# A change to a kernel

A Trainium2 kernel in Tile. Each change is traced through the code before it is run; then its result is given, and at the end why.

## The inputs

From the reference program:

~~~python
D_MODEL = 1024
BATCH = 1
SEQ = 2048
DEPTH = 1
CHUNK = 64
N_META = 16
N_MIXERS = 4
NORM_EPS = 1e-6
S5_GROUP = 16
S5_GROUPS = D_MODEL // S5_GROUP
S5_STATE = 64
S5_DT_MIN = 1e-3
S5_DT_MAX = 1e-1
RG_WIDTH = (4 * D_MODEL // 3) // 64 * 64
RG_BLOCKS = 16
RG_BLOCK = RG_WIDTH // RG_BLOCKS
RG_CONV = 4
RG_C = 8.0
SB_HEADS = 16
SB_HEAD_DIM = D_MODEL // SB_HEADS
SB_QBLOCK = 128
HG_HEADS = 8
HG_HEAD_DIM = D_MODEL // HG_HEADS
HG_BLOCK = math.gcd(CHUNK, N_META)
D_FF = (8 * D_MODEL // 3 + 127) // 128 * 128
FFN_CONV = 3
kernel_name = 'hybrid_streaming_encoder'
_first_inputs = setup_inputs
_narrow_inputs = setup_inputs
~~~

The reference program's inputs, by name, type and shape:

~~~text
x: float32 [1, 2048, 1024]
meta_tokens: float32 [16, 1024]
norm_mix: float32 [1, 1024]
norm_ffn: float32 [1, 1024]
s5_w_in: float32 [1, 1024, 1024]
s5_lam_re: float32 [1, 64, 64]
s5_lam_im: float32 [1, 64, 64]
s5_log_dt: float32 [1, 64]
s5_b_re: float32 [1, 64, 64, 16]
s5_b_im: float32 [1, 64, 64, 16]
s5_c_re: float32 [1, 64, 16, 64]
s5_c_im: float32 [1, 64, 16, 64]
s5_d: float32 [1, 1024]
s5_w_glu: float32 [1, 1024, 2048]
rg_w_in: float32 [0, 1024, 2688]
rg_conv_w: float32 [0, 4, 1344]
rg_conv_b: float32 [0, 1344]
rg_w_a: float32 [0, 16, 84, 84]
rg_b_a: float32 [0, 1344]
rg_w_i: float32 [0, 16, 84, 84]
rg_b_i: float32 [0, 1344]
rg_lambda: float32 [0, 1344]
rg_w_out: float32 [0, 1344, 1024]
sb_w_qkv: float32 [0, 1024, 3072]
sb_q_norm: float32 [0, 64]
sb_k_norm: float32 [0, 64]
sb_w_out: float32 [0, 1024, 1024]
hg_w_in: float32 [0, 1024, 4096]
hg_gamma: float32 [1, 1024]
hg_o_norm: float32 [0, 1024]
hg_w_out: float32 [0, 1024, 1024]
ffn_w_up: float32 [1, 1024, 5632]
ffn_conv_w: float32 [1, 3, 5632]
ffn_conv_b: float32 [1, 5632]
ffn_w_down: float32 [1, 2816, 1024]
~~~

## The kernel

This version passes the check below. Parts that the changes do not touch are left out, as marked.

~~~python
import itertools
import math
from contextlib import ExitStack
import concourse.bass as bass
import concourse.tile as tile
from concourse import mybir
from concourse.masks import make_identity
from concourse._compat import with_exitstack
F16 = mybir.dt.float16
F32 = mybir.dt.float32
AF = mybir.ActivationFunctionType
ALU = mybir.AluOpType
P = 128
D = 1024
DK = 8
T = 16
NCB = 8
G = 8
FF = 2816
NF = 22
EPS = 1e-6
WS = 16.0
YS = 0.25
GS = 64.0
AS = 1.0 / 16.0
def _split(v, bits):
    m, e = math.frexp(v)
    return math.ldexp(math.floor(m * 2.0 ** bits), e - bits)
TWO_PI = 2.0 * math.pi
# ... lines 30 to 32 left out
RND = 1.5 * 2.0 ** 23
PI_IN = 3.1415925
@with_exitstack
def tile_kernel(ctx: ExitStack, tc: tile.TileContext, x, meta, norm_mix, norm_ffn, w_in, lam_re, lam_im, log_dt,
                b_re, b_im, c_re, c_im, d_skip, w_glu, w_up, conv_w, conv_b, w_down, out):
    nc = tc.nc
    V, A, PE, PO, SY = nc.vector, nc.scalar, nc.tensor, nc.gpsimd, nc.sync
    x3 = x[0].rearrange("(k t) d -> t k d", t=T)
    o3 = out[0].rearrange("(k t) d -> t k d", t=T)
    const = ctx.enter_context(tc.tile_pool(name="const", bufs=1))
    dram = ctx.enter_context(tc.tile_pool(name="dram", bufs=1, space=bass.MemoryType.DRAM))
    ident = const.tile([P, P], F32, name="ident")
    make_identity(nc, ident)
    mhalf = const.tile([P, 1], F32, name="mhalf")
    V.memset(mhalf, -0.5)
    gains = const.tile([P, 16], F32, name="gains")
    cwt = const.tile([P, 4, 44], F32, name="cwt")
    yd = dram.tile([T, P, D], F32, name="yd")
    ymd = dram.tile([P, 2, NCB], F32, name="ymd")
    h1d = dram.tile([T, P, D], F32, name="h1d")
    hd = [dram.tile([8, 64, 28 * P], F16, name=f"hd{i}") for i in range(2)]
    wcd = dram.tile([231, P, 2, 512], F16, name="wcd")
    def rstd_of(pool, ss, n, nm):
        ms = pool.tile([P, 1], F32, tag="ms", bufs=4, name=f"ms{nm}")
        PO.tensor_scalar(ms[:n], ss[:n], 1.0 / D, EPS, op0=ALU.mult, op1=ALU.add)
        r = pool.tile([P, 1], F32, tag="rs", bufs=4, name=f"rs{nm}")
        PO.tensor_tensor(r[:n], ms[:n], mhalf[:n], op=ALU.pow)
        return r
    def mm3(ps, sh, sl, mh, ml, first, last):
        PE.matmul(out=ps, lhsT=sh, rhs=mh, start=first, stop=False)
        PE.matmul(out=ps, lhsT=sh, rhs=ml, start=False, stop=False)
        PE.matmul(out=ps, lhsT=sl, rhs=mh, start=False, stop=last)
    ctx.enter_context(tc.manual_schedule())
    psum = ctx.enter_context(tc.tile_pool(name="psum", bufs=2, space=bass.MemoryType.PSUM))
    cl = ctx.enter_context(ExitStack())
    big = cl.enter_context(tc.tile_pool(name="big", bufs=1))
    gl = cl.enter_context(tc.tile_pool(name="gl", bufs=1))
    wg, yT, gps, wg_eng = [], {}, {}, [PO]
    def alloc_wg():
        wg.extend(big.tile([P, DK, 2 * D], F16, tag=f"big{i}", name=f"wg{i}") for i in range(2))
    def split_wg(i, pool, tag, bufs):
        dk, hh = divmod(i, 2)
        cs_ = slice(D * hh, D * hh + D)
        st = pool.tile([P, D], F32, tag=tag, bufs=bufs, name=f"gst{dk}_{hh}")
        PO.dma_start(out=st, in_=w_glu[0, dk * P:(dk + 1) * P, cs_])
        yield
        if wg_eng[0] is V:
            V.tensor_scalar(wg[0][:, dk, cs_], st, GS, None, op0=ALU.mult)
            V.scalar_tensor_tensor(wg[1][:, dk, cs_], st, GS, wg[0][:, dk, cs_], op0=ALU.mult, op1=ALU.subtract)
        else:
            A.activation(st, st, AF.Copy, scale=GS)
            A.copy(wg[0][:, dk, cs_], st)
            PO.tensor_tensor(wg[1][:, dk, cs_], st, wg[0][:, dk, cs_], op=ALU.subtract)
    yts = {}
    def tile_of_step(n):
        return n // 2 + 8 * (n % 2)
    def load_y(t, tile_of, d0=0, d1=DK):
        yts[t] = tile_of("yt", [P, D], F32, f"yt{t}_{d0}")
        SY.dma_start(out=yts[t][:, 0:P * (d1 - d0)], in_=yd[tile_of_step(t), :, P * d0:P * d1])
    def prep_y(t, tile_of, d0=0, d1=DK, eng=A):
        w = P * (d1 - d0)
        if t not in yT:
            yT[t] = gl.tile([P, 2, DK, P], F16, tag="yT", bufs=2, name=f"yT_{t}")
        yt = yts.pop(t)
        yh = [tile_of("yh", [P, D], F16, f"yh{t}_{d0}_{i}") for i in range(2)]
        if eng is A:
            A.activation(yh[0][:, 0:w], yt[:, 0:w], AF.Copy, scale=YS)
        else:
            V.tensor_scalar(yh[0][:, 0:w], yt[:, 0:w], YS, None, op0=ALU.mult)
        V.scalar_tensor_tensor(yh[1][:, 0:w], yt[:, 0:w], YS, yh[0][:, 0:w], op0=ALU.mult, op1=ALU.subtract)
        for i in range(2):
            SY.dma_start_transpose(out=yT[t][:, i, d0:d1], in_=yh[i][:, 0:w])
    def glu_mm(t, d0=0, d1=DK):
        if t not in gps:
            tags = ("u", "u", "v", "v") if t % 2 == 0 else ("t", "t", "y", "y")
            gps[t] = [psum.tile([P, 512], F32, tag=tags[i], name=f"g{t}_{i}") for i in range(4)]
        for dk in range(d0, d1):
            for (a, b) in ((0, 0), (0, 1), (1, 0)):
                for o in range(4):
                    PE.matmul(out=gps[t][o], lhsT=yT[t][:, a, dk], rhs=wg[b][:, dk, 512 * o:512 * o + 512],
                              start=(dk == 0 and a + b == 0), stop=(dk == DK - 1 and a == 1))
    with ExitStack() as c2:
        ld = c2.enter_context(tc.tile_pool(name="ld", bufs=2, side="right"))
        s5 = c2.enter_context(tc.tile_pool(name="s5", bufs=1, side="right"))
        hnT = [big.tile([P, DK, T, P], F16, tag=f"big{i}", name=f"hnT{i}") for i in range(2)]
        hmT = [big.tile([P, DK, T], F16, name=f"hmT{i}") for i in range(2)]
        hl = s5.tile([P, 2, 2, D], F16, tag="yf", name="hl")
        junk = s5.tile([P, D], F32, tag="Toep", name="junk")
        xslots = {}
        def load_x(r, eng):
            if r == T:
                xt = s5.tile([P, D], F32, tag="tmp", name="xm")
            elif r < 3 or r >= 13:
                tag, bufs = (("S", 2), ("S", 2), ("Z", 1))[r if r < 3 else r - 13]
                xt = s5.tile([P, D], F32, tag=tag, bufs=bufs, name=f"xt{r}")
            else:
                if r % 2:
                    tag, bufs = (("Win", 1), ("CA", 2), ("CA", 2), ("U", 2), ("U", 2))[(r - 3) // 2]
                    xslots[r // 2] = s5.tile([P, 2, D], F32, tag=tag, bufs=bufs, name=f"xs{r}")
                xt = xslots[(r - 1) // 2 if r % 2 == 0 else r // 2][:, 1 - r % 2]
            n = P if r < T else T
            eng.dma_start(out=xt[:n], in_=x3[T - 1 - r] if r < T else meta)
            return xt
        def norm_a(r, xt):
            n = P if r < T else T
            ss = ld.tile([P, 1], F32, tag="ss", bufs=4, name=f"ss{r}")
            A.activation(junk[:n], xt[:n], AF.Square, accum_out=ss[:n])
            return rstd_of(ld, ss, n, f"a{r}")
        def norm_b(r, xt, rs):
            n = P if r < T else T
            hi, lo = hl[:n, r % 2, 0], hl[:n, r % 2, 1]
            A.activation(hi, xt[:n], AF.Copy, scale=rs[:n])
            V.scalar_tensor_tensor(lo, xt[:n], rs[:n], hi, op0=ALU.mult, op1=ALU.subtract)
            for t, s in zip(hnT if r < T else hmT, (hi, lo)):
                SY.dma_start_transpose(out=t[:, :, r, :] if r < T else t, in_=s)
        NG = NCB * G
        pre = s5.tile([P, NG, T + 1], F32, name="pre")
        pim = s5.tile([P, NG, T + 1], F32, name="pim")
        coef = s5.tile([P, 4, NG], F32, name="coef")
        asc = s5.tile([P, 7, 2, 32], F32, name="asc")
        sgn = s5.tile([P, 1], F32, name="sgn")
        eye = s5.tile([P, T], F32, name="eye")
        ddg = s5.tile([P, NCB, T], F32, name="ddg")
        def setup_load():
            gst = ld.tile([16, P], F32, tag="gst", bufs=1, name="gst")
            SY.dma_start(out=gst[0:8], in_=norm_mix[0].rearrange("(a p) -> a p", p=P))
            SY.dma_start(out=gst[8:16], in_=norm_ffn[0].rearrange("(a p) -> a p", p=P))
            return gst
        def setup(gst):
            tg = psum.tile([P, 512], F32, tag="t", name="tg")
            PE.transpose(out=tg[:, 0:16], in_=gst, identity=ident[:16, :16])
            V.tensor_scalar(gains[:, 0:8], tg[:, 0:8], WS, None, op0=ALU.mult)
            V.tensor_copy(gains[:, 8:16], tg[:, 8:16])
        def zero_kd():
            zero = ld.tile([P, 7 * T], F32, tag="zero", bufs=1, name="zero")
            V.memset(zero, 0.0)
            for i in range(2):
                SY.dma_start(out=kd[i].rearrange("h g x -> (h g) x")[:, 0:7 * T], in_=zero)
        def params():
            V.memset(sgn[0:64], 1.0)
            V.memset(sgn[64:128], -1.0)
            lst = ld.tile([64, 2, 2, 64], F32, tag="lst", bufs=1, name="lst")
# ... lines 175 to 177 left out
            ldt = ld.tile([64, 1], F32, tag="ldt", bufs=1, name="ldt")
            A.dma_start(out=ldt, in_=log_dt.rearrange("a g -> g a"))
            def tmp(nm):
                t = ld.tile([P, NG], F32, tag=f"q_{nm}", bufs=1, name=f"q_{nm}")
                return t
            ee, mag, n, s, hs, co, abm = (tmp(v) for v in ("ee", "mag", "n", "s", "hs", "co", "abm"))
            V.memset(ee, math.e)
            dt = ld.tile([64, 1], F32, tag="dt", bufs=1, name="dt")
# ... lines 186 to 188 left out
            zst = ld.tile([64, 2, 2, 64], F32, tag="zst", bufs=1, name="zst")
            V.tensor_scalar(zst, lst, dt, None, op0=ALU.mult)
            yield
            lam = ld.tile([P, 4, NG], F32, tag="lam", bufs=1, name="lam")
            tl = psum.tile([P, 4, NG], F32, tag="t", name="tl")
            for j, src in enumerate((lst, zst)):
                for i in range(2):
                    PE.transpose(out=tl[:, 2 * j + i], in_=src[:, i].rearrange("g c p -> g (c p)"),
                                 identity=ident[:64, :64])
            V.tensor_copy(lam, tl)
            lr, li, z, an = (lam[:, i] for i in range(4))
            dcol = ld.tile([P, NCB], F32, tag="dcol", bufs=1, name="dcol")
            SY.dma_start(out=dcol, in_=d_skip[0].rearrange("(cb c) -> c cb", c=P))
            yield
            for i in range(16):
                PO.tensor_tensor(mag[:, 4 * i:4 * i + 4], ee[:, 4 * i:4 * i + 4], z[:, 4 * i:4 * i + 4], op=ALU.pow)
                if i % 2:
                    yield
            V.tensor_reduce(eye, ident.rearrange("p (g h) -> p h g", h=T), axis=mybir.AxisListType.X, op=ALU.add)
            V.tensor_scalar(n, an, 1.0 / TWO_PI, RND, op0=ALU.mult, op1=ALU.add)
            V.tensor_tensor(ddg, dcol.unsqueeze(2).to_broadcast([P, NCB, T]),
# ... lines 210 to 246 left out
            while m < T:
# ... lines 248 to 251 left out
                w = [s5.tile([P, 2, NG, 8], F32, tag="wit", bufs=2, name=f"pw{m}_{i}") for i in range(2)]
# ... lines 253 to 261 left out
            ta = psum.tile([P, 512], F32, tag="t", name="ta")
# ... lines 263 to 268 left out
            for l in range(6):
                r0, i0 = asc[:, l, 0], asc[:, l, 1]
                t3 = ld.tile([P, 32], F32, tag="t3", bufs=1, name=f"t3_{l}")
                t4 = ld.tile([P, 32], F32, tag="t4", bufs=1, name=f"t4_{l}")
# ... lines 273 to 278 left out
        kd = [dram.tile([T, G, 23 * T], F32, name=f"kd{i}") for i in range(2)]
        ud = [dram.tile([T, P, P + 1], F32, name=f"ud{i}") for i in range(3)]
        wv = w_in[0].rearrange("(dk p) n -> p dk n", p=P)
        wt, U = {}, {}
        def load_win(cb):
            if 0 < cb < 3:
                st = s5.tile([P, DK, P], F32, tag="wit", bufs=2, name=f"wst{cb}")
            else:
                st = ld.tile([P, DK, P], F32, tag="wst", bufs=1, name=f"wst{cb}")
            SY.dma_start(out=st, in_=wv[:, :, cb * P:(cb + 1) * P])
            return st
        def split_win(cb, st):
            wp = ld.tile([P, 2, DK, 16, 8], F16, tag="win", bufs=3, name=f"win{cb}")
            ws = [wp[:, i] for i in range(2)]
            for dk in range(DK):
                src = st[:, dk].rearrange("p (g h) -> p h g", h=16)
                (V.tensor_scalar(ws[0][:, dk], src, gains[:, dk:dk + 1], None, op0=ALU.mult) if cb in (1, 2) else A.activation(ws[0][:, dk], src, AF.Copy, scale=gains[:, dk:dk + 1]))
                V.scalar_tensor_tensor(ws[1][:, dk], src, gains[:, dk:dk + 1], ws[0][:, dk], op0=ALU.mult,
                                       op1=ALU.subtract)
                yield
            wt[cb] = [t.rearrange("p dk h g -> p dk (h g)") for t in ws]
        um = {}
        ump = {}
        def emit_u_meta(cbs):
            ps = psum.tile([P, len(cbs), T], F32, tag="t", name=f"um{cbs[0]}")
            for i, cb in enumerate(cbs):
                wh, wl = wt[cb]
                for dk in range(DK):
                    mm3(ps[:, i], wh[:, dk], wl[:, dk], hmT[0][:, dk], hmT[1][:, dk], dk == 0, dk == DK - 1)
                ump[cb] = ps[:, i]
        def evict_u_meta(cb):
            um[cb] = s5.tile([P, T], F32, tag="um", bufs=3, name=f"ums{cb}")
            A.activation(um[cb], ump.pop(cb)[:, ::-1], AF.Copy, scale=1.0 / WS)
# ... lines 312 to 314 left out
        def emit_u(cb, q, part=None, w=1, tag=0, dks=range(DK)):
            wh, wl = wt[cb]
            if (cb, q) not in ups:
                ups[cb, q] = psum.tile([P, 4, P], F32, tag=utags[tag], name=f"u{cb}_{q}")
            ps = ups[cb, q]
            r = slice(0, 4) if part is None else slice(part, part + w)
            rr = slice(4 * q + r.start, 4 * q + r.stop)
            for dk in dks:
                mm3(ps[:, r], wh[:, dk], wl[:, dk], hnT[0][:, dk, rr], hnT[1][:, dk, rr], dk == 0, dk == DK - 1)
        def evict_u(cb, q):
            if cb not in um:
                if cb not in ump:
                    emit_u_meta([cb])
                evict_u_meta(cb)
            tag = "us" if cb > 2 or len(done) > 11 else ("us", "us", "sta", "stb")[len(done) % 4]
            us = s5.tile([P, 4, P + 1], F32, tag=tag, bufs=2 if tag == "us" else 1, name=f"us{cb}_{q}")
            PO.tensor_copy(us[:, :, 0:1], um[cb][:, 4 * q:4 * q + 4].unsqueeze(2))
            A.activation(us[:, :, 1:P + 1], ups.pop((cb, q)), AF.Copy, scale=1.0 / WS)
            SY.dma_start(out=ud[cb % 3][4 * q:4 * q + 4].rearrange("r c k -> c r k"), in_=us)
            done.add((cb, q))
        def load_u(cb):
            U[cb] = s5.tile([P, 2, G, P + 1], F32, tag="U", bufs=2, name=f"U{cb}")
            for f in range(2):
                SY.dma_start(out=U[cb][:, f], in_=ud[cb % 3][8 * f:8 * f + 8].rearrange(
                    "r (h g) k -> (r h) g k", g=G))
        Win, CA, Toep, Bb, Z, S, WI, CS, KS = {}, {}, {}, {}, {}, {}, {}, {}, {}
        def load_bc(cb, eng=PO):
            gs = slice(G * cb, G * cb + G)
            xs = []
            for i in range(2):
                t = s5.tile([P, G, T], F32, tag=f"X{i}", name=f"X{i}_{cb}")
                for c, b in enumerate((b_re, b_im) if i == 0 else (b_im, b_re)):
                    eng.dma_start(out=t[64 * c:64 * c + 64], in_=b[0, gs].rearrange("g p h -> p g h"))
                xs.append(t)
            ct = s5.tile([P, 3, 64], F32, tag="ct", name=f"ct{cb}")
            for i, cc in enumerate((c_re, c_im, c_re)):
                eng.dma_start(out=ct[:, i], in_=cc[0, gs].rearrange("g h p -> (g h) p"))
            return xs, ct
        def gen_b(cb, xs):
            gs = slice(G * cb, G * cb + G)
            cf = [coef[:, i, gs].unsqueeze(2).to_broadcast([P, G, T]) for i in range(4)]
            bb = s5.tile([P, G + 1, T], F32, tag="bb", bufs=2, name=f"bb{cb}")
            bs = s5.tile([P, G, T], F32, tag="bs", name=f"bs{cb}")
            t1 = s5.tile([P, G, T], F32, tag="bt1", name=f"bt1_{cb}")
            t2 = s5.tile([P, G, T], F32, tag="bt2", name=f"bt2_{cb}")
            V.memset(bb[:, G], 0.0)
            V.tensor_tensor(t1, xs[0], cf[0], op=ALU.mult)
            V.tensor_tensor(t2, xs[1], cf[1], op=ALU.mult)
            yield
            V.tensor_tensor(bb[:, 0:G], t1, t2, op=ALU.add)
            yield
            V.tensor_tensor(t1, xs[1], cf[2], op=ALU.mult)
            V.tensor_tensor(t2, xs[0], cf[3], op=ALU.mult)
            yield
            V.tensor_tensor(bs, t1, t2, op=ALU.subtract)
            yield
            Bb[cb] = bb
            WI[cb] = []
            sh = [P, G, 8, T]
            for f in range(2):
                wit = s5.tile([P, G, 8, T], F32, tag="wit", bufs=2, name=f"wit{cb}_{f}")
                tm = s5.tile([P, G, 8, T], F32, tag="tmp", name=f"wtm{cb}_{f}")
                ts_ = slice(8 * f, 8 * f + 8)
                V.tensor_tensor(wit, pre[:, gs, ts_].unsqueeze(3).to_broadcast(sh),
                                bb[:, 0:G].unsqueeze(2).to_broadcast(sh), op=ALU.mult)
                yield
                V.tensor_tensor(tm, pim[:, gs, ts_].unsqueeze(3).to_broadcast(sh),
                                bs.unsqueeze(2).to_broadcast(sh), op=ALU.mult)
                yield
                V.tensor_tensor(wit, wit, tm, op=ALU.add)
                WI[cb].append(wit)
                yield
        def transp(cb):
            win = s5.tile([P, 2, G, P], F32, tag="Win", name=f"Win{cb}")
            for f in range(2):
                for gq in range(2):
                    pt = psum.tile([P, 4, P], F32, tag="t", name=f"wt{cb}_{f}_{gq}")
                    for i in range(4):
                        PE.transpose(out=pt[:, i], in_=WI[cb][f][:, 4 * gq + i].rearrange("p a b -> p (a b)"),
                                     identity=ident)
                    A.copy(win[:, f, 4 * gq:4 * gq + 4], pt)
            Win[cb] = win
        def transp_c(cb, ct):
            pc = psum.tile([P, 2, P], F32, tag="t", name=f"pc{cb}")
            for i in range(2):
                PE.transpose(out=pc[:, i], in_=ct[:, i:i + 2].rearrange("p a b -> p (a b)"), identity=ident)
            cs = s5.tile([P, 2, G, T], F32, tag="cs", name=f"cs{cb}")
            A.activation(cs[:, 0].rearrange("p a b -> p (a b)"), pc[:, 0], AF.Copy, scale=sgn)
            A.activation(cs[:, 1].rearrange("p a b -> p (a b)"), pc[:, 1], AF.Copy, scale=-1.0)
            CS[cb] = cs
        def gen_c(cb):
            cs = CS[cb]
            ca = s5.tile([P, G, T + 1, T], F32, tag="CA", bufs=2, name=f"CA{cb}")
            sh = [P, 4, T + 1, T]
            for gh in range(2):
                g4 = slice(4 * gh, 4 * gh + 4)
                gg = slice(G * cb + 4 * gh, G * cb + 4 * gh + 4)
                tm = s5.tile([P, 4, T + 1, T], F32, tag="tmp", name=f"ctm{cb}_{gh}")
                V.tensor_tensor(ca[:, g4], pre[:, gg].unsqueeze(3).to_broadcast(sh),
                                cs[:, 0, g4].unsqueeze(2).to_broadcast(sh), op=ALU.mult)
                yield
                V.tensor_tensor(tm, pim[:, gg].unsqueeze(3).to_broadcast(sh),
                                cs[:, 1, g4].unsqueeze(2).to_broadcast(sh), op=ALU.mult)
                yield
                V.tensor_tensor(ca[:, g4], ca[:, g4], tm, op=ALU.add)
                yield
            CA[cb] = ca
        def emit_k(cb):
            ca = CA[cb]
            kp = psum.tile([P, 2, 256], F32, tag="t", name=f"kp{cb}")
# ... lines 425 to 435 left out
            ks = s5.tile([P, 2, 256], F32, tag="ks", name=f"ks{cb}")
# ... lines 437 to 441 left out
        def load_toep(cb):
            k_ = kd[cb % 2]
            tp = s5.tile([P, G, 256], F32, tag="Win" if cb == NCB - 1 else "Toep", name=f"Toep{cb}")
            for r in range(8):
                SY.dma_start(out=tp[16 * r:16 * r + 16], in_=k_[:, :, 16 * r:16 * r + 256])
            Toep[cb] = tp
        def emit_v(cb, tag="v"):
            s = s5.tile([P, 4, 2, P], F32, tag="S", bufs=2, name=f"S{cb}")
            for q2 in range(2):
                vp = psum.tile([P, 2, 2, P], F32, tag=tag, name=f"vp{cb}_{q2}")
                for q in range(2):
                    for c in range(2):
                        for f in range(2):
                            for e in range(2):
                                g = 4 * q2 + 2 * q + e
                                PE.matmul(out=vp[64 * e:64 * e + 64, q, c],
                                          lhsT=Win[cb][:, f, g, 64 * c:64 * c + 64], rhs=U[cb][:, f, g, 0:P],
                                          start=(f == 0), stop=(f == 1))
                A.copy(s[:, 2 * q2:2 * q2 + 2].rearrange("p a b c -> p (a b c)"),
                       vp.rearrange("p a b c -> p (a b c)"))
            S[cb] = s
        def cstep(cb, l, dst, src, n, nm):
# ... lines 464 to 466 left out
            ta = s5.tile([P, 4, 2, 64], F32, tag="sta", name=f"sta{nm}")
            tb = s5.tile([P, 4, 2, 64], F32, tag="stb", name=f"stb{nm}")
# ... lines 469 to 490 left out
        def emit_z(cb):
            z = s5.tile([P, G, P], F32, tag="Z", name=f"Z{cb}")
            for c in range(2):
                for e in range(2):
                    SY.dma_start(out=z.rearrange("p (q e) k -> p e q k", e=2)[64 * c:64 * c + 64, e],
                                 in_=S[cb][64 * e:64 * e + 64, :, c])
            Z[cb] = z
        def emit_y(cb, mid=None):
            u, tp, ca, z = U[cb], Toep[cb], CA[cb], Z[cb]
            mp = psum.tile([P, 2], F32, tag="y", name=f"mp{cb}")
            for b in range(2):
                for f in range(2):
                    c0 = 224 if f == 0 else 96
                    for i in range(4):
                        g = 4 * b + i
                        PE.matmul(out=mp[32 * i:32 * i + 32, b:b + 1], lhsT=tp[:, g, c0:c0 + 32],
                                  rhs=u[:, 1 - f, g, 0:1], start=(f == 0), stop=(f == 1))
            mf = s5.tile([P, 2], F32, tag="mf", name=f"mf{cb}")
            A.activation(mf, mp, AF.Gelu_apprx_tanh)
            A.dma_start(out=ymd[:, :, cb], in_=mf)
            yf = s5.tile([P, T, G, T], F32, tag="yf", name=f"yf{cb}")
            for gp in range(4):
                yp = psum.tile([P, 2, 256], F32, tag="y", name=f"yp{cb}_{gp}")
                for i in range(2):
                    g = 2 * gp + i
                    PE.matmul(out=yp[:, i], lhsT=u[:, 1, g, 1:P + 1], rhs=tp[:, g], start=True, stop=False)
                    PE.matmul(out=yp[:, i, P:256], lhsT=u[:, 0, g, 1:P + 1], rhs=tp[:, g, 0:P], start=False, stop=False)
                    PE.matmul(out=yp[:, i], lhsT=z[:, g], rhs=ca[:, g, 1:T + 1].rearrange("p a b -> p (a b)"),
                              start=False, stop=True)
                A.activation(yf[:, :, 2 * gp:2 * gp + 2].rearrange("p t g h -> p g t h"),
                             yp.rearrange("p g (t h) -> p g t h", h=T), AF.Gelu_apprx_tanh)
                if mid:
                    mid(gp)
            PO.dma_start(out=yd[0:T, :, cb * P:(cb + 1) * P].rearrange("t k c -> k t c"),
                         in_=yf.rearrange("p t g h -> p t (g h)"))
        def drive(*gens):
            gens = list(gens)
            while gens:
                for g in list(gens):
                    if next(g, 0) == 0:
                        gens.remove(g)
        cst = s5.tile([44, 4, P], F32, tag="ks", name="cst")
        def load_cst():
            for i in range(4):
                src = conv_w[0, i] if i < 3 else conv_b[0]
                SY.dma_start(out=cst[:, i], in_=src.rearrange("(a p) -> a p", p=P))
        par = params()
        seq = [0, 1, T] + list(range(2, T))
        xt, na = {}, {}
        xt[0] = load_x(0, SY)
        ws = {0: load_win(0)}
        gst = setup_load()
        next(par)
        for r in seq[1:3]:
            xt[r] = load_x(r, SY)
        ws[1] = load_win(1)
        xt[2] = load_x(2, SY)
        ws[2] = load_win(2)
        xt[3] = load_x(3, SY)
        next(par)
        na[0] = norm_a(0, xt[0])
        setup(gst)
        plan = {0: "s", 1: "s", 2: "s", 3: "su", 5: ("h04", "h14", "h24"), 7: ("h06", "h16", "h26"), 8: ("e00", "e10"),
                9: ("e20",), 11: ("m022", "m123"), 12: ("e01", "e11", "e21", "m220"), 13: ("w",),
                14: (), 15: ("m031", "k", "b", "p", "c", "e02", "e12", "e22", "e03", "l", "m132", "t", "m233",
                              "x", "e13", "e23")}
        psteps = {**{i: 1 for i in range(0, 11)}, 11: 1, 12: 2, 13: 1, 14: 1, 15: 1, 16: 1}
        for i, r in enumerate(seq):
            if i == 0:
                norm_b(r, xt.pop(r), na.pop(r))
                drive(split_win(0, ws.pop(0)))
            for r2 in seq[i + 2:i + 3] if i else seq[1:3]:
                na[r2] = norm_a(r2, xt[r2])
            if i:
                norm_b(r, xt.pop(r), na.pop(r))
            if i + 5 < len(seq):
                xt[seq[i + 5]] = load_x(seq[i + 5], A)
            if 0 < i < 3:
                drive(split_win(i, ws.pop(i)))
            if r == 5:
                bc = load_bc(0, SY)
            if r == 6:
                zero_kd()
                load_cst()
            for _ in range(psteps.get(i, 0)):
                next(par, 0)
            for e in plan.get(r, ()):
                if e == "s":
                    for cb in range(min(3, r + 1)):
                        for part in range(r + 1) if r == cb else (r,):
                            emit_u(cb, 0, part=part, tag=cb)
                elif e == "u":
                    emit_u_meta([0, 1, 2])
                elif e[0] == "h":
                    for part in (int(e[2]) % 4,):
                        emit_u(int(e[1]), 1, part=part, w=2, tag=(3, 4, 0)[int(e[1])])
                elif e == "p":
                    drive(par)
                elif e == "b":
                    drive(gen_b(0, bc[0]))
                elif e == "k":
                    transp_c(0, bc[1])
                elif e == "c":
                    drive(gen_c(0))
                elif e == "t":
                    transp(0)
                elif e == "w":
                    ws[3] = load_win(3)
                elif e == "x":
                    drive(split_win(3, ws.pop(3)))
                elif e == "l":
                    load_u(0)
                elif e[0] == "m":
                    emit_u(int(e[1]), int(e[2]), tag=int(e[3]))
                else:
                    evict_u(int(e[1]), int(e[2]))
        quads = [(cb, q) for cb in range(3, NCB) for q in range(4)]
        takes = [3, 3, 3, 3, 4, 4, 0, 0]
        wn = 4
        emit_v(0)
        tcv = psum.tile([P, 4, 44], F32, tag="t", name="tcv")
        for i in range(4):
            PE.transpose(out=tcv[:, i], in_=cst[:, i], identity=ident[:44, :44])
        V.tensor_scalar(cwt[:, 0:3], tcv[:, 0:3], 1.0 / GS, None, op0=ALU.mult)
        V.tensor_copy(cwt[:, 3], tcv[:, 3])
        bcn = load_bc(1)
        wgs = []
        NY = (5, 7)
        def s5_tile(kind, shape, dt, nm):
            if kind == "yt" and nm == "yt0_0":
                return ld.tile(shape, dt, tag="wst", bufs=1, name=nm)
            tag, bufs = ("us", 2) if kind == "yh" else ("U", 2) if nm[2] == "1" else ("S", 2)
            return s5.tile(shape, dt, tag=tag, bufs=bufs, name=nm)
        def wg_load(i):
            wgs.append(split_wg(i, *((s5, "wit", 2) if i in (6, 7, 11, 12) else (ld, "win", 3))))
            next(wgs[i])
        def wg_split(i0, i1, eng=PO):
            for i in range(i0, i1):
                wg_eng[0] = eng
                next(wgs[i], 0)
                if len(wgs) < 16:
                    wg_load(len(wgs))
        for p in range(NCB - 1):
            take = quads[:takes[p]]
            quads = quads[takes[p]:]
            pen = p + 2 == NCB
            def uq(i, dks=range(DK)):
                if i < len(take):
                    emit_u(*take[i], dks=dks)
                    if DK - 1 in dks:
                        evict_u(*take[i])
            ct = bcn[1]
            if pen:
# ... lines 644 to 646 left out
                load_y(0, s5_tile, 0, NY[0])
            fills = [gen_c(p)] * (p > 0) + [gen_b(p + 1, bcn[0])]
            if wn < NCB:
                fills.append(split_win(wn, load_win(wn)))
                wn += 1
            if p:
                emit_y(p - 1, (lambda gp: wg_split(gp, gp + (gp < 3))) if pen else None)
            if pen:
                fills.append(prep_y(0, s5_tile, 0, NY[0], V) for _ in range(1))
# ... lines 656 to 658 left out
            if pen:
                load_u(p + 1)
            drive(fills, scan(p))
            transp_c(p + 1, ct)
            uq(0)
            if not pen:
                load_u(p + 1)
            emit_k(p)
            uq(1)
# ... lines 668 to 697 left out
    hc2 = ctx.enter_context(tc.tile_pool(name="hc2", bufs=1, side="right"))
    hc = [hc2.tile([P, 28, 8, 64], F16, name=f"hc{i}") for i in range(2)]
    m2T = hc2.tile([P, DK, 4], F16, name="m2T")
    fw = ctx.enter_context(tc.tile_pool(name="fw", bufs=1, side="right"))
    NP = NH = NF // 2
# ... lines 703 to 721 left out
    NR = 9
    NA = 4
    NW = 4
    def w_load():
        if pos["load"] < len(loads):
            l = loads[pos["load"]]
            t = wst[l] = fw.tile([P, D], F32, tag="wst", bufs=NW, name=f"fst{pos['load']}")
            m, ab = divmod(l[2], 2)
            c = 2 * m + NF * ab + l[3]
            SY.dma_start(out=t.rearrange("p (dk n) -> p dk n", n=P),
                         in_=w_up[0].rearrange("(dk p) n -> p dk n", p=P)[:, :, c * P:(c + 1) * P])
            pos["load"] += 1
    def w_chain(x_, m):
        if (x_, m) not in tdone:
            tdone.add((x_, m))
            w_flush()
            s0, s1 = wst["u", x_, m, 0], wst["u", x_, m, 1]
            lo_, hi_ = slice(0, 512), slice(512, 1024)
            tm = wtmp[x_, m] = fw.tile([P, 512], F32, tag="wtmp", bufs=1, name=f"wtmp{x_}_{m}")
            PO.tensor_tensor(tm, s1[:, lo_], s0[:, lo_], op=ALU.subtract)
            PO.tensor_tensor(s1[:, lo_], s1[:, hi_], s1[:, lo_], op=ALU.subtract)
            PO.tensor_tensor(s0[:, lo_], s1[:, lo_], s0[:, lo_], op=ALU.add)
            PO.tensor_tensor(s0[:, hi_], s0[:, hi_], s0[:, lo_], op=ALU.subtract)
    def w_unit():
# ... lines 746 to 751 left out
        w = wc[units[n]] = (fw if sl_ < NA else ring[0]).tile([P, 2, 512], F16, tag=f"wc{sl_}", bufs=1, name=f"wc{n}")
# ... lines 753 to 763 left out
    def w_flush():
        while w_los:
            w, src, u = w_los.pop(0)
            V.scalar_tensor_tensor(w[:, 1], src, GS, w[:, 0], op0=ALU.mult, op1=ALU.subtract)
            SY.dma_start(out=wcd[kept[u[:1] + u[2:]]], in_=w)
            for l in [l for l in wst if users[l] == u]:
                del wst[l]
                w_load()
    def keep_down():
        lo_, hi_ = slice(0, 512), slice(512, 1024)
        st, n = {}, itertools.count()
        def load(j):
            if j < NH:
                for r in range(2):
                    st[j, r] = fw.tile([P, D], F32, tag="wst", bufs=NW, name=f"dst{j}_{r}")
                    f = j + NH * r
                    PO.dma_start(out=st[j, r], in_=w_down[0, f * P:(f + 1) * P])
        load(0)
        pend = None
        for j in range(NH):
# ... lines 784 to 786 left out
            ta, tb = (fw.tile([P, 512], F32, tag="wtmp", bufs=1, name=f"dtmp{j}_{i}") for i in range(2))
# ... lines 788 to 791 left out
            for (s, j_, i), src, sm in steps:
                if sm:
                    PO.tensor_tensor(src, sm[0], sm[1], op=sm[2])
                w = fw.tile([P, 2, 512], F16, tag=f"wc{next(n) % NA}", bufs=1, name=f"wk{s}_{j_}_{i}")
# ... lines 796 to 803 left out
    def w_units(upto):
        w_flush()
        while pos["unit"] <= upto:
            if pos["unit"] >= len(units):
                return
            w_unit()
    with ExitStack() as c3:
        gp = c3.enter_context(tc.tile_pool(name="gp", bufs=2, side="right"))
        x2 = {}
        def load_x2(t):
            if t < T:
                x2[t] = gp.tile([P, D], F32, tag="x2", name=f"x2_{t}")
                PO.dma_start(out=x2[t], in_=x3[tile_of_step(t)])
        hns = {}
        def split2(dst, src):
            A.copy(dst[:, 0], src)
            V.tensor_tensor(dst[:, 1], src, dst[:, 0], op=ALU.subtract)
        kd_ = keep_down()
        def keep(n):
            for _ in range(n):
                next(kd_, None)
        def glu_post(t):
            pt, h1 = gps.pop(t), x2.pop(t)
            j, odd = divmod(t, 2)
            sg = gp.tile([P, D], F32, tag="sg", bufs=1, name=f"sg{t}")
            ss = gp.tile([P, 1], F32, tag="ss", name=f"ss2_{t}")
# ... lines 830 to 838 left out
            hn = hns[t] = gp.tile([P, D], F32, tag="hn", name=f"hn{t}")
# ... lines 840 to 842 left out
            hl = gp.tile([P, 2, n, P], F16, tag=f"hl{odd}", bufs=1, name=f"hl{t}")
# ... lines 844 to 846 left out
            def turn(c0, c1):
                if odd and t < T - 1:
                    if c1 < 28:
                        return
                    c0 = 8
                for i in range(2):
                    SY.dma_start_transpose(out=hc[i][:, c0:c1, j, :], in_=hf[0:64, i, P * (c0 - b0):P * (c1 - b0)])
# ... lines 854 to 877 left out
        ytm, xm = (gp.tile(sh, F32, tag=nm, bufs=1, name=nm) for sh, nm in (([P, 2, DK], "ytm"), ([16, P], "xm")))
        def meta_load():
            for b in range(2):
                for tt in range(2):
                    SY.dma_start(out=ytm[64 * b:64 * b + 64, tt],
                                 in_=ymd.rearrange("(i t h) b cb -> b t i h cb", t=2, h=16)[b, tt])
            SY.dma_start(out=xm, in_=meta[14:16].rearrange("t (c p) -> (t c) p", p=P))
        def glu_meta():
            ym = gp.tile([P, DK, 2, 2], F16, tag="ym", bufs=1, name="ym")
# ... lines 887 to 889 left out
            pm = psum.tile([P, 16, 4], F32, tag="u", name="gm")
# ... lines 891 to 897 left out
            px = psum.tile([P, 16], F32, tag="v", name="pxm")
            PE.transpose(out=px, in_=xm, identity=ident[:16, :16])
            gm = gp.tile([P, 16, 4], F32, tag="gms", bufs=1, name="gms")
            A.activation(gm, pm, AF.Copy, scale=1.0 / (GS * YS))
            gs = gp.tile([P, 16, 2], F32, tag="gss", bufs=1, name="gss")
            V.tensor_tensor(gs, gm[:, :, 0:2], gm[:, :, 2:4], op=ALU.add)
            hm = gp.tile([P, DK, 2], F32, tag="hm", bufs=1, name="hm")
            sq = gp.tile([P, DK, 2], F32, tag="sq", bufs=1, name="sqm")
# ... lines 906 to 909 left out
            sm = gp.tile([P, 2], F32, tag="sm", bufs=1, name="sm")
            V.tensor_reduce(sm, sq.rearrange("p c t -> p t c"), axis=mybir.AxisListType.X, op=ALU.add)
            return hm, sm
        def glu_meta2(hm, sm):
            one = gp.tile([P, P], F32, tag="sg", bufs=1, name="one")
            V.memset(one, 1.0)
            pr = psum.tile([P, 2], F32, tag="t", name="prm")
            PE.matmul(out=pr, lhsT=one, rhs=sm, start=True, stop=True)
            rm = gp.tile([P, 2], F32, tag="rm", bufs=1, name="rm")
            V.tensor_scalar(rm, pr, 1.0 / D, EPS, op0=ALU.mult, op1=ALU.add)
            PO.tensor_tensor(rm, rm, mhalf.to_broadcast([P, 2]), op=ALU.pow)
            V.tensor_tensor(hm, hm, rm.unsqueeze(1).to_broadcast([P, DK, 2]), op=ALU.mult)
            V.tensor_tensor(hm, hm, gains[:, 8:16].unsqueeze(2).to_broadcast([P, DK, 2]), op=ALU.mult)
            A.copy(m2T[:, :, 0:2], hm)
            V.tensor_tensor(m2T[:, :, 2:4], hm, m2T[:, :, 0:2], op=ALU.subtract)
        def gp_tile(kind, shape, dt, nm):
            return gp.tile(shape, dt, tag=kind, name=nm)
        gfr = gp.tile([P, D], F32, tag="gfr", bufs=1, name="gfr")
        PO.dma_start(out=gfr, in_=norm_ffn.to_broadcast([P, D]))
# ... lines 929 to 943 left out
        for t in range(1, T):
# ... lines 945 to 956 left out
            if t == T - 1:
                cl.close()
                ring[0] = fl = ctx.enter_context(tc.tile_pool(name="fl", bufs=2))
# ... lines 960 to 969 left out
    fa = ctx.enter_context(tc.tile_pool(name="fa", bufs=1))
    fp = ctx.enter_context(tc.tile_pool(name="fp", bufs=2, side="right"))
    act = fa.tile([P, NF, T, 64], F32, name="act")
    actr = act.rearrange("p f (r a) b -> p f r (a b)", r=2)
    act16 = actr.bitcast(F16).rearrange("p f r (i n) -> p f r i n", i=2)
    halo = fa.tile([P, 44, 2], F32, name="halo")
    BLK = {1: 0, 2: 4, 6: 20, 5: 8, 7: 12, 4: 16, 3: 24}
    tagc = itertools.cycle("uvt")
    bank, hus, t8s, pms, evict = {}, {}, {}, {}, {}
    LU, LD = 6, 5
    queue, clock = {}, [0]
    def later(d, fn):
        queue.setdefault(clock[0] + d, []).append(fn)
    def tick():
        clock[0] += 1
        for fn in queue.pop(clock[0], []):
            fn()
    def halo_mm(w, k0, pm):
        w = w.rearrange("p a (dk n) -> p a dk n", n=P)
        for d in range(4):
            PE.matmul(out=pm, lhsT=w[:, 0, d], rhs=m2T[:, k0 + d], start=d == 0, stop=False)
        for d in range(4):
            PE.matmul(out=pm[:, 0:2], lhsT=w[:, 1, d], rhs=m2T[:, k0 + d, 0:2], start=False, stop=d == 3)
    def conv(kb, m, e):
# ... lines 994 to 997 left out
        y = act[:, f] if ab == 0 else fp.tile([P, T, 64], F32, tag="yb", name=f"y{kb}_{m}_{e}")
# ... lines 999 to 1003 left out
        def taps():
            V.scalar_tensor_tensor(y, hu[:, 1:17], cwt[:, 1, c:c + 1], y, op0=ALU.mult, op1=ALU.add)
            V.scalar_tensor_tensor(y, hu[:, 0:16], cwt[:, 0, c:c + 1], y, op0=ALU.mult, op1=ALU.add)
            if ab and f < NH:
                for r, dst in ((0, yr[:, 0]), (1, actr[:, f, 1])):
                    V.scalar_tensor_tensor(dst, actr[:, f, r], AS, yr[:, r], op0=ALU.mult, op1=ALU.mult)
            elif ab:
                V.scalar_tensor_tensor(y, act[:, f], AS, y, op0=ALU.mult, op1=ALU.mult)
        def hi(r):
            A.copy(act16[:, f, r, 0], yr[:, r])
        def lo(r):
            V.tensor_tensor(act16[:, f, r, 1], yr[:, r], act16[:, f, r, 0], op=ALU.subtract)
        def add11():
            for i in range(2):
                PO.tensor_tensor(yr[:, 0], yr[:, 0], act16[:, f - NH, 0, i], op=ALU.add)
# ... lines 1019 to 1030 left out
    def up(kb, m, i):
        w = wc.pop(("u", kb, m, i))
        pb = bank[m, i] = psum.tile([P, 8, 64], F32, tag=next(tagc), name=f"p{kb}_{m}_{i}")
# ... lines 1034 to 1038 left out
        if i == 1:
            for e in range(2):
                hus[m, e] = fl.tile([P, 18, 64], F32, tag=f"hu{e}", name=f"hu{kb}_{m}_{e}")
            evict[m] = [1, 2, 6, 7, 4, 5, 3]
        h0, h1 = hus[m, 0], hus[m, 1]
        if kb == 0:
            if i in (1, 5):
                pms[m, i] = psum.tile([P, 8], F32, tag="y", name=f"pm{m}_{i}")
            if i == 1:
                halo_mm(w, 0, pms[m, 1][:, 0:4])
            elif i == 2:
                halo_mm(w, 4, pms[m, 1][:, 4:8])
                ta = t8s[m] = fl.tile([P, 8], F32, tag="t8a", name=f"t8a{m}")
                A.copy(ta, pms.pop((m, 1)))
                q = fl.tile([P, 4], F32, tag="t4", bufs=1, name=f"t4a{m}")
                PO.tensor_tensor(q, ta[:, 0:4], ta[:, 4:8], op=ALU.add)
                PO.tensor_tensor(h0[:, 0:2, 0], q[:, 0:2], q[:, 2:4], op=ALU.add)
            elif i == 5:
# ... lines 1057 to 1059 left out
                tb = fl.tile([P, 8], F32, tag="t8b", bufs=1, name=f"t8b{m}")
                A.copy(tb, pms.pop((m, 5)))
                q = fl.tile([P, 4], F32, tag="t4", bufs=1, name=f"t4b{m}")
# ... lines 1063 to 1092 left out
    def mix_flush(keep=0):
        while len(mix_los) > keep:
            mix_los.pop(0)()
# ... lines 1096 to 1109 left out
    STAGES = [[((0, 0), ("12", 1), ("22", 1)), ((NH, 0), ("12", 1), ("11", -1))],
# ... lines 1111 to 1113 left out
    LAST = {"12": 0, "21": 1, "11": 2, "22": 3}
    CTAG = {"12": (fl, "hu1"), "21": (fl, "hu1"), "11": (fl, "hu0"), "22": (fp, "yb")}
    def down(kb):
        rows = slice(64 * kb, 64 * kb + 64)
        h4, o4 = (d.rearrange("(t e) k d -> e k t d", e=2) for d in (h1d, o3))
        res = {}
        def part(c, q):
            r, n = int(c[0]) - 1, int(c[1]) - 1
            return slice(4 * r + 2 * q, 4 * r + 2 * q + 2), slice(512 * n, 512 * n + 512)
        def load_res(c, q):
            tt, cs_ = part(c, q)
            pool, tag = CTAG[c]
            res[c, q] = pool.tile([P, 2, 512], F32, tag=tag, name=f"res{kb}_{c}_{q}")
            for e in range(2):
                SY.dma_start(out=res[c, q][64 * e:64 * e + 64], in_=h4[e, rows, tt, cs_])
        def store_res(c, q, t):
            tt, cs_ = part(c, q)
            for e in range(2):
                A.dma_start(out=o4[e, rows, tt, cs_][:, t], in_=res[c, q][64 * e:64 * e + 64, t])
        def mix_a(j):
            mix(ALU.add, (j, 0), (j, 0), (j + NH, 1))
        def mix_b(j):
            mix(ALU.add, (j, 1), (j, 1), (j + NH, 1))
        def mix_d(j):
            mix(ALU.subtract, (j, 1), (j, 1), (j, 0), V)
        def mix_e(j):
            mix(ALU.subtract, (j + NH, 0), (j + NH, 0), (j, 0), V if j % 2 else PO)
        plan = {}
        def put(s, j, fn, *args):
            plan.setdefault((s, j), []).append(lambda: fn(*args))
# ... lines 1144 to 1146 left out
        for j, at in enumerate((5, 5, 6, 6, 7, 8)):
# ... lines 1148 to 1158 left out
        for s, prods in enumerate(STAGES):
            n = len(prods)
            tags = ["ut", "ut", "vy", "vy"] if n == 2 else "utut"
            po = {(t4, i): psum.tile([P, 512], F32, tag=tags[t4][i], name=f"po{kb}_{s}_{t4}_{i}")
                  for t4 in range(4) for i in range(n)}
            def step(j):
                w_units(uindex["d", kb, s, j, n - 1] + LD)
                mix_flush()
                for _ in range(n):
                    tick()
                for fn in plan.get((s, j), []):
                    fn()
            def down_mm(j, t4, i):
                f0, r = prods[i][0]
                w = wc["d", kb, s, j, i]
                cs_ = slice(P * t4, P * t4 + P)
                mm3(po[t4, i], act16[:, f0 + j, r, 0, cs_], act16[:, f0 + j, r, 1, cs_], w[:, 0], w[:, 1], j == 0,
                    j == NH - 1)
# ... lines 1177 to 1203 left out
    def turn_hd(b0, b1):
        for i in range(2):
            SY.dma_start_transpose(out=hc[i][:, b0:b1].rearrange("p b j k -> p b (j k)"),
                                   in_=hd[i].rearrange("j k c -> (j k) c")[:, P * b0:P * b1])
# ... lines 1208 to 1213 left out
_INS = ['x', 'meta_tokens', 'norm_mix', 'norm_ffn', 's5_w_in', 's5_lam_re', 's5_lam_im', 's5_log_dt', 's5_b_re',
        's5_b_im', 's5_c_re', 's5_c_im', 's5_d', 's5_w_glu', 'ffn_w_up', 'ffn_conv_w', 'ffn_conv_b', 'ffn_w_down']
_OUTS = [((1, 2048, 1024), 'float32')]
def kernel(**inputs):
# ... lines 1218 to 1224 left out
    for name in _INS:
        a = _np.ascontiguousarray(inputs[name])
        arrays[f"in_{name}_dram"] = a
        args.append(nc.dram_tensor(f"in_{name}_dram", a.shape, _mybir.dt.from_np(a.dtype), kind="ExternalInput").ap())
    for i, (shape, dtype) in enumerate(_OUTS):
        dt = _mybir.dt.from_np(_np.dtype(dtype))
        args.append(nc.dram_tensor(f"out_{i}_dram", shape, dt, kind="ExternalOutput").ap())
# ... lines 1232 to 1237 left out
~~~

## The check

Each version is built for the chip and then run in the instruction-level simulator with its race detector on. The run must end, and the outputs must be finite and agree with the reference within bounds. A version can fail by a data race, a semaphore race, a deadlock, NaN or inf, wrong values, a read of memory that it has not written, or a refusal by the build. The simulator fills memory that was never written with NaN and refuses most reads of bytes that still belong to an earlier tile. Tile gives a tile its slot at its first write; tiles of one tag take their slots in the order in which the code first writes them, while other ready work may be reordered; a deadlock over slots is found when the kernel is built.

## Change 1, to the kernel above

~~~diff
--- before.py
+++ after.py
@@ -116,18 +116,17 @@
         s5 = c2.enter_context(tc.tile_pool(name="s5", bufs=1, side="right"))
         hnT = [big.tile([P, DK, T, P], F16, tag=f"big{i}", name=f"hnT{i}") for i in range(2)]
         hmT = [big.tile([P, DK, T], F16, name=f"hmT{i}") for i in range(2)]
-        hl = s5.tile([P, 2, 2, D], F16, tag="yf", name="hl")
         junk = s5.tile([P, D], F32, tag="Toep", name="junk")
         xslots = {}
         def load_x(r, eng):
             if r == T:
                 xt = s5.tile([P, D], F32, tag="tmp", name="xm")
-            elif r < 3 or r >= 13:
-                tag, bufs = (("S", 2), ("S", 2), ("Z", 1))[r if r < 3 else r - 13]
+            elif r < 3 or r == T - 1:
+                tag, bufs = (("S", 2), ("S", 2), ("Z", 1))[r % 5]
                 xt = s5.tile([P, D], F32, tag=tag, bufs=bufs, name=f"xt{r}")
             else:
                 if r % 2:
-                    tag, bufs = (("Win", 1), ("CA", 2), ("CA", 2), ("U", 2), ("U", 2))[(r - 3) // 2]
+                    tag, bufs = (("Win", 1), ("CA", 2), ("CA", 2), ("U", 2), ("U", 2), ("yf", 1))[(r - 3) // 2]
                     xslots[r // 2] = s5.tile([P, 2, D], F32, tag=tag, bufs=bufs, name=f"xs{r}")
                 xt = xslots[(r - 1) // 2 if r % 2 == 0 else r // 2][:, 1 - r % 2]
             n = P if r < T else T
@@ -140,11 +139,16 @@
             return rstd_of(ld, ss, n, f"a{r}")
         def norm_b(r, xt, rs):
             n = P if r < T else T
-            hi, lo = hl[:n, r % 2, 0], hl[:n, r % 2, 1]
-            A.activation(hi, xt[:n], AF.Copy, scale=rs[:n])
-            V.scalar_tensor_tensor(lo, xt[:n], rs[:n], hi, op0=ALU.mult, op1=ALU.subtract)
-            for t, s in zip(hnT if r < T else hmT, (hi, lo)):
-                SY.dma_start_transpose(out=t[:, :, r, :] if r < T else t, in_=s)
+            dg = ld.tile([P, P], F32, tag="dg", bufs=2, name=f"dg{r}")
+            PO.tensor_scalar(dg[:n, :n], ident[:n, :n], rs[:n], None, op0=ALU.mult)
+            for h in range(2):
+                pt = psum.tile([P, 4, P], F32, tag="t", name=f"xT{r}_{h}")
+                for i in range(4):
+                    c = P * (4 * h + i)
+                    PE.matmul(out=pt[:, i, :n], lhsT=xt[:n, c:c + P], rhs=dg[:n, :n], start=True, stop=True)
+                hi, lo = (t[:, 4 * h:4 * h + 4, r] if r < T else m[:, 4 * h:4 * h + 4] for t, m in zip(hnT, hmT))
+                A.copy(hi, pt[:, :, :n])
+                V.tensor_tensor(lo, pt[:, :, :n], hi, op=ALU.subtract)
         NG = NCB * G
         pre = s5.tile([P, NG, T + 1], F32, name="pre")
         pim = s5.tile([P, NG, T + 1], F32, name="pim")
@@ -535,77 +539,62 @@
                 src = conv_w[0, i] if i < 3 else conv_b[0]
                 SY.dma_start(out=cst[:, i], in_=src.rearrange("(a p) -> a p", p=P))
         par = params()
-        seq = [0, 1, T] + list(range(2, T))
+        seq = list(range(T)) + [T]
         xt, na = {}, {}
         xt[0] = load_x(0, SY)
         ws = {0: load_win(0)}
         gst = setup_load()
         next(par)
-        for r in seq[1:3]:
+        for r in range(1, 5):
             xt[r] = load_x(r, SY)
         ws[1] = load_win(1)
-        xt[2] = load_x(2, SY)
+        for r in range(5, T):
+            xt[r] = load_x(r, SY)
+        bc = load_bc(0, SY)
+        xt[T] = load_x(T, SY)
         ws[2] = load_win(2)
-        xt[3] = load_x(3, SY)
+        zero_kd()
+        load_cst()
         next(par)
         na[0] = norm_a(0, xt[0])
+        na[1] = norm_a(1, xt[1])
         setup(gst)
-        plan = {0: "s", 1: "s", 2: "s", 3: "su", 5: ("h04", "h14", "h24"), 7: ("h06", "h16", "h26"), 8: ("e00", "e10"),
-                9: ("e20",), 11: ("m022", "m123"), 12: ("e01", "e11", "e21", "m220"), 13: ("w",),
-                14: (), 15: ("m031", "k", "b", "p", "c", "e02", "e12", "e22", "e03", "l", "m132", "t", "m233",
-                              "x", "e13", "e23")}
-        psteps = {**{i: 1 for i in range(0, 11)}, 11: 1, 12: 2, 13: 1, 14: 1, 15: 1, 16: 1}
+        norm_b(0, xt.pop(0), na.pop(0))
+        drive(split_win(0, ws.pop(0)))
+        extra = {3: "P", 4: "P", 5: "P", 6: "P", 7: "P", 8: "PP", 9: "PP", 10: "PP", 11: "PPP", 12: "PPP", 13: "PPP", 14: "PP"}
         for i, r in enumerate(seq):
-            if i == 0:
-                norm_b(r, xt.pop(r), na.pop(r))
-                drive(split_win(0, ws.pop(0)))
-            for r2 in seq[i + 2:i + 3] if i else seq[1:3]:
+            if i + 2 < len(seq):
+                r2 = seq[i + 2]
                 na[r2] = norm_a(r2, xt[r2])
-            if i:
-                norm_b(r, xt.pop(r), na.pop(r))
-            if i + 5 < len(seq):
-                xt[seq[i + 5]] = load_x(seq[i + 5], A)
-            if 0 < i < 3:
-                drive(split_win(i, ws.pop(i)))
-            if r == 5:
-                bc = load_bc(0, SY)
-            if r == 6:
-                zero_kd()
-                load_cst()
-            for _ in range(psteps.get(i, 0)):
+            if i + 1 < len(seq):
+                r1 = seq[i + 1]
+                norm_b(r1, xt.pop(r1), na.pop(r1))
+            for _ in extra.get(i, ""):
                 next(par, 0)
-            for e in plan.get(r, ()):
-                if e == "s":
-                    for cb in range(min(3, r + 1)):
-                        for part in range(r + 1) if r == cb else (r,):
-                            emit_u(cb, 0, part=part, tag=cb)
-                elif e == "u":
-                    emit_u_meta([0, 1, 2])
-                elif e[0] == "h":
-                    for part in (int(e[2]) % 4,):
-                        emit_u(int(e[1]), 1, part=part, w=2, tag=(3, 4, 0)[int(e[1])])
-                elif e == "p":
-                    drive(par)
-                elif e == "b":
-                    drive(gen_b(0, bc[0]))
-                elif e == "k":
-                    transp_c(0, bc[1])
-                elif e == "c":
-                    drive(gen_c(0))
-                elif e == "t":
-                    transp(0)
-                elif e == "w":
+            if i in (2, 6):
+                drive(split_win(i // 2 - i // 6, ws.pop(i // 2 - i // 6)))
+                if i == 6:
                     ws[3] = load_win(3)
-                elif e == "x":
-                    drive(split_win(3, ws.pop(3)))
-                elif e == "l":
-                    load_u(0)
-                elif e[0] == "m":
-                    emit_u(int(e[1]), int(e[2]), tag=int(e[3]))
-                else:
-                    evict_u(int(e[1]), int(e[2]))
-        quads = [(cb, q) for cb in range(3, NCB) for q in range(4)]
-        takes = [3, 3, 3, 3, 4, 4, 0, 0]
+            if r == T:
+                emit_u_meta([0, 1])
+                break
+            emit_u(0, r // 4, part=r % 4, tag=r // 4)
+        for q in range(4):
+            evict_u(0, q)
+        load_u(0)
+        drive(par)
+        transp_c(0, bc[1])
+        for q in range(4):
+            emit_u(1, q, tag=(4, 0, 1, 2)[q])
+            if q == 0:
+                drive(gen_b(0, bc[0]))
+            if q == 2:
+                transp(0)
+                drive(gen_c(0))
+            evict_u(1, q)
+        drive(split_win(3, ws.pop(3)))
+        quads = [(cb, q) for cb in range(2, NCB) for q in range(4)]
+        takes = [4, 4, 4, 4, 4, 4, 0, 0]
         wn = 4
         emit_v(0)
         tcv = psum.tile([P, 4, 44], F32, tag="t", name="tcv")
~~~

### Trace

1. Hunks, in order.
- `hl` (tag "yf") goes away. `load_x` changes: r 13 and 14 share a "yf" tile of `[P, 2, D]`, and r 15 takes "S" through `r % 5`.
- `norm_b` drops the fp16 split and the DMA transposes. It uses a diagonal `dg` (new `ld` tag "dg", bufs 2), fp32 matmuls into PSUM tag "t", `A.copy` for hi and `V.tensor_tensor` for lo.
- The driver changes: `seq` is 0..15 then T, and all x loads go on SY ahead. cb 0 is emitted per r, cb 1 afterwards, and cb 2 moves into `quads`. `takes` becomes 4,4,4,4,4,4,0,0.

2. `load_x` indices. r=0 and 1 take "S", r=2 takes "Z". r=3 gives `(r-3)//2`=0, Win, in `xslots[1]`; r=4 reads `xslots[3//2]`=1, index `1-0`=1. r=7 takes CA and r=11 takes U. r=13 gives 5, "yf", in `xslots[6]`, and r=14 reads `xslots[13//2]`=6. r=15 gives `15%5`=0, "S". No even r reads a missing slot. The yf tile is 2*1024*4 = 8192 bytes, equal to `yf` itself at 16*8*16*4.

3. Does the x15 load jam SY? It is the third "S" tile and needs the slot of xt0 or xt1. xt0 is last read by the matmuls of `norm_b(0)`, written later in the code but on PE. Those need `norm_a(0)` (A), rstd and `dg` (PO), and "t" slots, one of them held by `tg`. `tg` needs `gst`, loaded before x1. Behind x15 on SY stand `load_bc`, xm, win2, the zero writes, cst and `dcol`. None of the printed readers ahead of `norm_b(0)` on A, V, PO or PE uses them. `V.memset(zero)` waits for nothing. No cycle shows.

4. `norm_b` shapes. `lhsT=xt[:n, c:c+P]` is K=n, M=128; `rhs=dg[:n,:n]` gives `pt[:, i, :n]`, which is x transposed with token column j scaled by `rs[j]`. c runs 0,128,256,384 for h=0 and 512..896 for h=1. `pt` is 4*128*4 = 2048 bytes, one bank. Each matmul has start and stop true. The Trainium skill's PSUM page says a first matmul clears bits, not data, so finished columns of the same bank survive. For r=T, n=16: outputs go to `hmT[:, 4h:4h+4]` of `[P,4,16]`, matching `pt[:, :, :16]`. The 16 by 16 corner of `dg` is fully written.

5. Operand legality. `dg` is made by GpSimd from SBUF only. hi is a ScalarE read of PSUM writing fp16 to SBUF. lo is a VectorE op with one PSUM input and `hi` in SBUF. lo reads `hi`, so the two reads of the bank are ordered. Scaling before rounding to fp16 is the same mathematics as before.

6. Loop coverage. Before the loop: `norm_a` 0 and 1, `norm_b(0)`. i=0: `norm_a(2)`, `norm_b(1)`, `emit_u(0,0,part=0)`. i=7: `norm_a(9)`, `norm_b(8)`, `emit_u(0,1,part=3)`. i=14: `norm_a(16)`, `norm_b(15)`. i=15: `norm_b(16)`, `emit_u(0,3,part=3,tag=3)`. i=16: the meta matmuls, then break. Each `rr` column is already normalised. The ss/ms/rs tags have 4 buffers for at most three live.

7. Splits and "wit". i=2 gives `1-0`=1; i=6 gives `3-1`=2. cb 1 and 2 sit in the two "wit" slots. The params tiles `pw` need those slots. Two `next` calls come before the loop; on the printed yields steps 3 to 10 are the pow yields. i=3..7 do 3..7, i=8 does 8 and 9, i=9 does 10 and 11. So `pw` begins at i=9 or later, after `split_win(2)`. `load_win(3)` reuses "wst" of cb 0, already split. Closed by the extra table.

8. xm in "tmp" now lives until `norm_b(16)` at i=15. Would params want "tmp" earlier? The printed params tiles use q_, wit, t3 and t4 among others, none of them "tmp"; lines 210 to 246 and 253 to 261 are left out. `gen_b` and `gen_c` use "tmp" only after the loop. Nothing printed collides.

9. PSUM. `utags` is left out. The earlier plan held (0,0),(1,0),(2,0),(0,1),(1,1) at tags 0 to 4 together, so tags 0..3 live at once fit. cb 1 then uses 4,0,1,2, each evicted in its own turn after all of cb 0 is out. "t": the meta tile stays live until `evict_u_meta(1)` in `evict_u(1,0)`. Meanwhile `pc` in `transp_c` needs "t". Slots come from a free pool, so the other slot serves `pc`. `transp(0)` comes at q=2, after the release.

10. "win", bufs 3: 0,1,2, then 3 after cb 0 ends, 4 in p=0 after cb 1 ends, 5 in p=1 after cb 2's quads in p=0, 6 in p=2 after cb 3's. Holds through 7. `quads` has 24 entries, `takes` sums to 24. (2,*) evicts in p=0 and `load_u(2)` comes in p=1. The ud index cb%3: (3,*) writes ud[0] in p=1 long after `load_u(0)`; (6,*) in p=4 follows `load_u(3)` in p=2.

11. `evict_u` tags. `done` reaches 8 before the loop, so us2_0 and us2_1 use "us", us2_2 "sta", us2_3 "stb" inside p=0, beside the scan's tiles. Sizes are 2064 and 2048, each with one buffer. `drive(fills, scan(p))` finishes before `uq(0)`, so these follow scan(0)'s uses and drain by a SY DMA before scan(1). The later `uq` calls are partly left out; four takes were already used at p=4.

12. First reads. `gen_b(0)` comes after `drive(par)`; `gen_c(0)` after `transp_c` sets `CS[0]`; `transp(0)` after `WI[0]`; `emit_v(0)` after `Win[0]` and `load_u(0)`. `bc` is loaded once, before. `cst` and `zero_kd` are kept. U slots come free from xs9 and xs11.

13. Space. Growth is `dg`, 2*512 = 1024 bytes. Printed tags in bytes: big 66048, const about 1344, gl 8192, s5 about 111552, ld about 23968 with `dg`; together 211104 against about 208 KiB. The remaining room, about 1,700 bytes, must hold any unseen tags, so the total cannot be closed, but the printed lines fit.

14. Forecast. No printed line gives a wrong value or an unordered access. The riskiest new access is the x15 load into a slot of "S" ahead of its readers, closed because `norm_b(0)` needs nothing behind it on SY. After it come the "t" slot held by the meta tile, and the SBUF total. The version is expected to pass, with deadlock or a space refusal as the remaining doubts.

Verdict before the run: it passes the check (chance of passing: 75 in 100).

### Result

The version passed the check. It also gave the right result on a Trainium2 chip.

## Why change 1 passed

A near version deadlocked:

~~~text
DeadlockException: Deadlock detected!
Tile pw1_1_893 (needed by I-896, InstTensorTensor from kernel.py::260) is waiting for a slot of tag 'wit' of pool 's5' (bufs=2); all of that tag's slots are held by pw1_0_892, wst2_173.
If the tiles on a line above must be live at the same time, raise bufs= for their tag or give some of them another tag.
  line 1222, in kernel: with _tile.TileContext(nc) as tc:
~~~

From that version to this one:

~~~diff
--- before.py
+++ after.py
@@ -572,6 +572,8 @@
             for _ in extra.get(i, ""):
                 next(par, 0)
-            if i == 3:
-                drive(split_win(1, ws.pop(1)))
+            if i in (2, 6):
+                drive(split_win(i // 2 - i // 6, ws.pop(i // 2 - i // 6)))
+                if i == 6:
+                    ws[3] = load_win(3)
             if r == T:
                 emit_u_meta([0, 1])
@@ -587,7 +589,4 @@
             if q == 0:
                 drive(gen_b(0, bc[0]))
-            if q == 1:
-                drive(split_win(2, ws.pop(2)))
-                ws[3] = load_win(3)
             if q == 2:
                 transp(0)
~~~

The tight place is the two-slot tag "wit". `load_win` puts the stages of cb 1 and cb 2 there (`0 < cb < 3`), and `params` later asks the same tag for two `pw` tiles. In this version `if i in (2, 6):` runs `drive(split_win(i // 2 - i // 6, ...))`, which is cb 1 at i=2 and cb 2 at i=6, so both stages have had their last reads by then. On the printed yields, two `next(par)` calls precede the loop and calls 3 to 10 end at the pow yields. `extra` makes call 11 only at i=9, so `pw` starts after both splits.

The near version split cb 1 at i == 3 but left `split_win(2, ...)` under `if q == 1:`, after `drive(par)`. Its message shows the outcome: `pw1_1_893` waits while `pw1_0_892` and `wst2_173` hold both slots. The freeing reads of `wst2`, the Vector instructions of `split_win(2)`, are written after that blocked work; the engine of the needing instruction, I-896, is not printed.

The rule comes from the message and the code: under `manual_schedule`, when all of a tag's slots are held, at least one of them must be released by last accesses that do not stand behind the instruction that needs the next tile of that tag, in its engine's written order or by depending on it.

The trace in hindsight. The forecast was right. Step 7 decided it: both "wit" stages are split before `pw` starts. Its call count rests on no further yields in the left-out parts of `params`. Step 14 ranked x15, "t" and space as the risks rather than "wit".

Step 13 is false in one sum and in what follows from it. "const about 1344": padded to 32 bytes, the printed tiles give 512+32+64+704 = 1312. Its s5 sum, 111552, holds with the same padding. The printed total is then 211072, leaving about 1,750 bytes.

The pass settles the build doubts: SY load order (step 3), the "t" slot (step 9) and space (step 13). Steps 8, 9 and 11 leaned on left-out lines of `params`, `utags` and `scan`. The chip run also gave the right result.

To carry over. When loads are hoisted into a tag that a stepped generator also uses, count its yields and check that every staged tile's last read is written before the step that needs the slot.
